# A change to a kernel

A Trainium2 kernel in raw Bass. Each change is traced through the code before it is run; then its result is given, and at the end why.

## The inputs

From the reference program:

~~~python
D_MODEL = 2048
BATCH = 1
SEQ = 256
DEPTH = 1
ATTN_WIDTH = D_MODEL // 2
ATTN_HEAD_DIM = 128
N_ATTN_HEADS = ATTN_WIDTH // ATTN_HEAD_DIM
SSM_WIDTH = D_MODEL - ATTN_WIDTH
SSM_HEAD_DIM = 64
N_SSM_HEADS = SSM_WIDTH // SSM_HEAD_DIM
N_SSM_GROUPS = 2
SSM_HEADS_PER_GROUP = N_SSM_HEADS // N_SSM_GROUPS
D_STATE = 128
SSM_CONV = 4
SSM_CHUNK = 256
SSM_CONV_CH = SSM_WIDTH + 2 * N_SSM_GROUPS * D_STATE
MOBA_BLOCK = 256
MOBA_TOPK = 3
MOBA_Q_CHUNK = 32
REL_BUCKETS = 32
REL_MAX_DIST = 128
FFN_DIM = 5632
FFN_CONV = 3
IN_COLS = 3 * ATTN_WIDTH + 2 * SSM_WIDTH + 2 * N_SSM_GROUPS * D_STATE + N_SSM_HEADS
EPS = 1e-6
D_MIX = D_MODEL
D_RWKV = D_MIX // 2
RWKV_HEAD = 64
RWKV_HEADS = D_RWKV // RWKV_HEAD
D_POOL = D_MIX - D_RWKV
POOL_WINDOWS = (2, 4, 8, 16)
N_POOL_GROUPS = len(POOL_WINDOWS)
POOL_GROUP = D_POOL // N_POOL_GROUPS
DECAY_LORA = max(32, int(round(1.8 * D_RWKV ** 0.5 / 32)) * 32)
AAA_LORA = max(32, int(round(1.8 * D_RWKV ** 0.5 / 32)) * 32)
def setup_inputs(seed=0):
    out = dict(first_inputs(seed))
    for name, value in second_inputs(seed + 1).items():
        if name != "x":
            out[name + "_2"] = value
    return out
def setup_inputs(seed=0):
    import zlib
    import numpy as np
    out = dict(_drawn_inputs(seed))
    spreads = {}
    factors = {'b_ada': 3.378,
     'norm_mix_g': 2.854,
     'attn_norm_g': 4.889,
     'conv_ssm_b': 8.0,
     'd_skip': 21.514,
     'ssm_norm_g': 4.38,
     'norm_ffn_g': 3.214,
     'conv_ffn_b': 8.0,
     'b_ada_2': 3.534,
     'w2_2': 2.808,
     'a0_2': 5.474,
     'ln_x_w_2': 5.15,
     'ln_x_b_2': 33.223,
     'pool_b_2': 21.428,
     'conv_b_2': 8.0,
     'pool_scale_2': 3.737,
     'norm2_g_2': 3.203}
    for name, (base, spread) in spreads.items():
        noise = np.random.default_rng([zlib.crc32(name.encode()), seed]).standard_normal(out[name].shape)
        drawn = base * np.exp(spread * noise) if base else spread * noise
        out[name] = jnp.asarray(drawn.astype(out[name].dtype))
    for name, factor in factors.items():
        out[name] = (out[name] * factor).astype(out[name].dtype)
    return out
~~~

## The kernel

This version passes the check below. Parts that the changes do not touch are left out, as marked.

~~~python
from contextlib import ExitStack
import numpy as np
import concourse.bass as bass
from concourse import mybir
F32 = mybir.dt.float32
F32R = mybir.dt.float32r
ALU = mybir.AluOpType
ACT = mybir.ActivationFunctionType
AX_X = mybir.AxisListType.X
P = 128
D = 2048
T = 256
KT = D // P
WIDTH = 1024
HT = WIDTH // P
# ... lines 16 to 32 left out
UNIT = 2048
# ... lines 34 to 56 left out
def slot_of(i, u0):
    return (u0 + i) % 4
# ... lines 59 to 87 left out
        return (i // (2 << m) == j // (2 << m)) & (i % (2 << m) >= (1 << m)) & (j % (2 << m) < (1 << m))
    def within(m):
        return np.where(i < CHUNK, m[:, :CHUNK], m[:, CHUNK:])
    put("low0", within(level(0)))
    put("up0", within(level(0).T))
    put("lev", np.concatenate([within(level(m)) for m in range(1, 6)], 1))
    put("strict_low", within(j < i))
    strict, incl = within(i < j), within(i <= j)
    put("mask3", np.concatenate([incl, strict, incl], 1))
    put("ident64", within(i == j))
    put("tri", i <= np.arange(T)[None, :])
    put("scan", np.broadcast_to(np.arange(T)[None, :] % CHUNK != 0, (P, T)))
    pos = np.arange(1, T + 1, dtype=np.float32)
    put("recip", np.broadcast_to(np.concatenate([1 / np.minimum(pos, w) for w in (2, 4, 8, 16)])[None], (P, 1024)))
    return c
def bucket_runs():
    d = np.arange(T)
    half = BUCKETS // 2
    large = half + (np.log(np.maximum(d, half).astype(np.float32) / half) / np.float32(np.log(MAX_DIST / half))
                    * half).astype(np.int32)
    b = np.where(d < half, d, np.minimum(large, BUCKETS - 1))
    return [(k, int(d[b == k][0]), int(d[b == k][-1])) for k in range(BUCKETS) if (b == k).any()]
class Steps:
    def __init__(self, eng, sem):
        self.eng, self.sem, self.off, self.k = eng, sem, 0, 0
    def add(self, ins):
        ins.then_inc(self.sem, 1)
        self.k += 1
    def settle(self):
        self.eng.wait_ge(self.sem, self.off + self.k)
    def link(self, ins):
        self.add(ins)
        self.settle()
def build_program(nc, a, out):
    with ExitStack() as ctx:
        def sem(name):
            return ctx.enter_context(nc.semaphore(name))
        def sb(stack, name, shape, dt=F32):
            return stack.enter_context(nc.sbuf_tensor(name, shape, dt))
# ... lines 127 to 133 stand in the diff
            rk_a = sb(under, "rk_a", [P, 4, T])
            y_raw = sb(under, "y_raw", [P, 4, T])
# ... lines 136 to 141 stand in the diff
        gain = sb(ctx, "gain", [P, KT])
        half_shift = sb(ctx, "half_shift", [P, 1])
        ident = sb(ctx, "ident", [P, P])
        ones = sb(ctx, "ones", [P, P])
        with ExitStack() as under:
# ... lines 147 to 152 stand in the diff
            first_raw = sb(s, "first_raw", [P, 4, D])
        with ExitStack() as s:
            hid_hi = sb(s, "hid_hi", [P, 2 * FFN_A, T], F32R)
# ... lines 156 to 162 stand in the diff
                logit_b = sb(under, "logit_b", [P, 4, 384])
                prob_t_b = sb(under, "prob_t_b", [P, 4, 384])
            xbc = sb(s, "xbc", [P, 12, T])
            z_ssm = sb(s, "z_ssm", [P, HT, T])
            qk = sb(s, "qk", [P, 16, T])
            v_tok = sb(s, "v_tok", [P, 2, WIDTH])
            tri = sb(s, "tri", [P, T])
            bias_row = sb(s, "bias_row", [HEADS, 384])
            relb = sb(s, "relb", [HEADS, BUCKETS])
# ... lines 172 to 178 stand in the diff
            with ExitStack() as t:
                dtcs = sb(t, "dtcs", [SSM_HEADS, 2, T])
# ... lines 181 to 187 stand in the diff
            rkv_b = sb(s, "rkv_b", [P, 6, T])
            v_a = sb(s, "v_a", [P, 2, T])
            wa_in = sb(s, "wa_in", [P, T])
            g_in = sb(s, "g_in", [P, 2, T])
            mu1 = sb(s, "mu1", [P, 27])
            ka1 = sb(s, "ka1", [P, HT])
            lora_g = sb(s, "lora_g", [P, 2, 2, P])
            wcon = sb(s, "wcon", [P, CCOL["tri"] - CCOL["head64"]])
            tmp_b = sb(s, "tmp_b", [P, 4, T])
            with ExitStack() as t:
                pool_w = sb(t, "pool_w", [P, 2, 4, T])
                pool_t2 = sb(t, "pool_t2", [P, HT, T])
                pool_t = sb(t, "pool_t", [P, HT, T])
                recip = sb(t, "recip", [P, 4, T])
                u_pool = sb(t, "u_pool", [P, HT, T])
            with ExitStack() as t:
                wk = [sb(t, f"wk{i}", [P, 6, T]) for i in range(2)]
                ar = [sb(t, f"ar{i}", [P, 2, T]) for i in range(2)]
                mats = [sb(t, f"mats{i}", [P, 4, 3, CHUNK]) for i in range(2)]
                n_low = [sb(t, f"n_low{i}", [P, 4, CHUNK]) for i in range(2)]
                inv = [sb(t, f"inv{i}", [P, 4, CHUNK]) for i in range(2)]
                inv_t = [sb(t, f"inv_t{i}", [P, 4, CHUNK]) for i in range(2)]
# ... lines 210 to 220 stand in the diff
        ada_loaded = [sem(f"ada_loaded{i}") for i in range(2)]
        par_in, c_in, c2_in, x_in, relb_in = sem("par_in"), sem("c_in"), sem("c2_in"), sem("x_in"), sem("relb_in")
        hi_ready, lo_ready = sem("hi_ready"), sem("lo_ready")
        units_used = sem("units_used")
        act_evac, dve_evac = sem("act_evac"), sem("dve_evac")
        ada_done, c_ready = sem("ada_done"), sem("c_ready")
        first_loaded = [sem(f"first_loaded{i}") for i in range(4)]
        dve_step = sem("dve_step")
        sq_ready, sq_used, var_ready, root_ready, rstd_ready = (
            sem("sq_ready"), sem("sq_used"), sem("var_ready"), sem("root_ready"), sem("rstd_ready"))
        n_t, n_hi, n_lo = sem("n_t"), sem("n_hi"), sem("n_lo")
        x_ready = sem("x_normed")
        hid_tap, hid_silu, hid_prod, hid_hi_s, hid_lo_s = (
            sem("hid_tap"), sem("hid_silu"), sem("hid_prod"), sem("hid_hi_ready"), sem("hid_lo_ready"))
        down_evac = sem("down_evac")
        stored = sem("stored")
        con_in, wkv_con_in, pool_in = sem("con_in"), sem("wkv_con_in"), sem("pool_in")
        bias_built, bias_out, bias_in = sem("bias_built"), sem("bias_out"), [sem(f"bias_in{b}") for b in range(2)]
        lora_wa_in, lora_g_in, x_out = sem("lora_wa_in"), sem("lora_g_in"), sem("x_out")
        x_back = [sem(f"x_back{i}") for i in range(3)]
        def pcol(name, j=0, n=1, rows=P):
            return par[0:rows, PCOL[name] + j:PCOL[name] + j + n]
        def at(t3, j):
            return t3[:, bass.ds(j, 1), :].rearrange("p a t -> p (a t)")
        def col(t2, j):
            return t2[:, bass.ds(j, 1)]
        def pc(name, j):
            return par[:, bass.ds(PCOL[name] + j, 1)]
        made = {}
        def S(name):
            if name not in made:
                made[name] = sem(name)
            return made[name]
        STATS = [16, 4, 4, 8, 16, 16, 16, 16, 16]
        sq_base = [sum(STATS[:i]) for i in range(len(STATS) + 1)]
        N_H1, N_SSM, N_ATT, N_F1, N_H2, N_POOL, N_RWKV, N_F2 = 0, 16, 24, 32, 48, 64, 72, 80
        def first_pair(q):
            return (SHIFT_M, SCALE_M)[q % 2] + q // 2
        def ada_after(pairs, i):
# ... lines 260 to 274 left out
        block = ctx.enter_context(nc.Block())
        @block.sync
        def _(sp):
            def load_w(u, slot, first=False):
                if not first:
                    sp.wait_ge(units_used, u - 1)
                src = a["w_stream"][bass.ds(u, 1)].rearrange("a p n -> p (a n)")
                sp.dma_start(w_raw[:, slot], src).then_inc(w_loaded[slot], 16)
# ... lines 283 to 366 left out
        def ssm_head(pe, mm, h):
# ... lines 368 to 372 left out
            mm(ps[rows, 1 + j % 2, 0:T], x_tok[:, 0, xs], lm[:, h % 4, 0:T], start=True, stop=False)
            mm(ps[rows, 1 + j % 2, P:T], x_tok[:, 1, xs], lm[:, h % 4, T:384], start=False,
# ... lines 375 to 397 left out
        def wkv_pe(pe, mm, pair, i):
# ... lines 399 to 416 left out
            for s, g, b in both:
                pe.wait_ge(S("kk_sq"), g + 1)
                mm(ps[:, b + 1, T:512], head64, wtmp[s][:, 3], start=True, stop=True).then_inc(S("kk_sum"), 1)
            pair(*units[2])
            pair(*units[3])
            for s, g, b in both:
                pe.wait_ge(S("rk"), g + 1)
                pe.wait_ge(S("v_tok"), g + 1)
                mm(ps[:, b + 2, 0:T], head64, wtmp[s][:, 3], start=True, stop=True).then_inc(S("rk_sum"), 1)
# ... lines 426 to 446 left out
            for m in range(5):
                for s, g, b in both:
                    NL = by_chunk(wtmp[s][:, 0])
# ... lines 450 to 477 left out
                for s, g, b in both:
                    YT = by_chunk(wtmp[s][:, 2])
# ... lines 480 to 490 left out
            for q in range(4):
                t, p = q // 2, slice(64 * (q % 2), 64 * (q % 2) + 64)
                tt = slice(64 * q, 64 * q + 64)
                for s, g, b in both:
                    if q == 0:
                        pe.wait_ge(S("inverted"), g + 1)
                        pe.wait_ge(S("mv"), g + 1)
# ... lines 498 to 526 left out
                for k, src, n in ((0, u_tok[s], 0), (1, tok[s][:, 2], 2)):
                    for t in range(2):
                        for h, p in enumerate(HALVES):
                            for e, rows in enumerate(HALVES):
                                last = mm(ps[rows, b + h, T + t * 64:T + t * 64 + 64], src[p, t, rows],
                                          mats[s][p, 2 * e + t, n, :], start=k == 0 and t == 0, stop=k == 1 and t == 1,
                                          skip_group_check=True)
                last.then_inc(S("y_mm"), 1)
            for s, g, b in both:
                pe.wait_ge(S("y"), g + 1)
                mm(ps[:, b + 1, 0:T], head64, wk[s][:, 0], start=True, stop=True).then_inc(S("y_sum"), 1)
            pe.wait_ge(lora_g_in, 16 * i + 16)
            for s, g, b in both:
                mm(ps[:, b + 2, 0:T], lora_g[:, s, 0, :], g_in[:, 0], start=True, stop=False)
                mm(ps[:, b + 2, 0:T], lora_g[0:32, s, 1, :], g_in[0:32, 1], start=False,
                   stop=True).then_inc(S("g_mm"), 1)
            for s, g, b in both:
                pe.wait_ge(S("y_sq"), g + 1)
                mm(ps[:, b + 1, T:512], head64, wtmp[s][:, 0], start=True, stop=True).then_inc(S("y_sq_sum"), 1)
            for u in units[6:]:
                pair(*u)
        @block.tensor
        def _(pe):
            mm = nc.tensor.matmul
            pe.nop().then_inc(units_used, 2)
            def stat(s, tiles=None, b=0):
                if s:
                    pe.wait_ge(var_ready, s)
                for k in tiles or range(STATS[s]):
                    q = sq_base[s] + k
                    pe.wait_ge(sq_ready, q + 1)
                    mm(bank(b), ones[:], tmp[:, q % 4], start=k == 0, stop=k == STATS[s] - 1).then_inc(sq_used, 1)
            def three(o, hi, lo, r_hi, r_lo, first, last, **kw):
                mm(o, hi, r_hi, start=first, stop=False, **kw)
                mm(o, hi, r_lo, start=False, stop=False, **kw)
                return mm(o, lo, r_hi, start=False, stop=last, **kw)
            def chunk(u0, e0, n0, kind, n_all=UNITS, i0=0):
                def body(c, par_):
                    pe.wait_ge(act_evac, c + (e0 + 1))
                    pe.wait_ge(dve_evac, c + (e0 + 1))
# ... lines 567 to 573 stand in the diff
                                last = three(bank(4 * par_ + i), w_h[:, w], w_l[:, w], h_hi[:, k], h_lo[:, k],
                                             k == 0, k == KT - 1)
                        elif kind == "cols":
                            for kk in range(4):
                                k = 4 * i + kk
                                for j in range(4):
                                    w = slice(kk * 512 + j * P, kk * 512 + j * P + P)
                                    last = three(bank(4 * par_ + j), w_h[:, w], w_l[:, w], h_hi[:, k],
                                                 h_lo[:, k], k == 0, k == KT - 1)
                        else:
                            for kk in range(4):
                                k = 4 * i + kk
                                w = slice(kk * 512, kk * 512 + 512)
                                for j in range(2):
                                    o, t = ps[:, 4 * par_ + j, :], slice(j * P, j * P + P)
                                    mm(o, h_hi[:, k, t], w_h[:, w], start=k == 0, stop=False)
                                    mm(o, h_lo[:, k, t], w_h[:, w], start=False, stop=False)
                                    last = mm(o, h_hi[:, k, t], w_l[:, w], start=False, stop=k == KT - 1)
                        last.then_inc(units_used, 1)
                return body
            def down(u0, hc0, e_next, n):
                pe.wait_ge(act_evac, e_next + 2)
                pe.wait_ge(dve_evac, e_next + 2)
                def body(b, first=False):
# ... lines 598 to 604 stand in the diff
                            last = three(o, w_h[:, w], w_l[:, w], at(hid_hi, 4 * b + i),
                                         at(hid_lo, 4 * b + i), first and i == 0 and j % 2 == 0, False,
                                         skip_group_check=True)
                        last.then_inc(units_used, 1)
                body(0, True)
                with pe.Fori(1, n // 4) as b:
                    body(b)
            def opens(n):
                pe.wait_ge(act_evac, n + 1)
                pe.wait_ge(dve_evac, n + 1)
            def pair(u, n, k0, first, n0=None, ks=(0, 8)):
# ... lines 616 to 622 stand in the diff
                    for j in range(2):
                        w = slice(k * 256 + j * P, k * 256 + j * P + P)
                        last = three(ps[:, n % 2, j * T:j * T + T], w_h[:, w], w_l[:, w], h_hi[:, k0 + k], h_lo[:, k0 + k],
                                     first and k == 0 and j == 0, False, skip_group_check=True)
                if ks[1] == 8:
                    last.then_inc(units_used, 1)
# ... lines 629 to 635 stand in the diff
                        pe.wait_ge(n_lo, N_H2 + k + 1)
                    w = slice(k * P, k * P + P)
                    last = three(o, w_h[:, w], w_l[:, w], h_hi[:, k], h_lo[:, k], k == 0, k == KT - 1)
                last.then_inc(units_used, 1)
            pe.wait_ge(con_in, 16)
            stat(0)
# ... lines 642 to 648 stand in the diff
                                 k == 0 and j % 2 == 0, False, skip_group_check=True)
                last.then_inc(units_used, 1)
            chunk(U_IN1, IN1, N_H1, "tile", i0=FIRST_IN1)(0, 0)
            chunk_runs(pe, 1, 6, IN1, chunk(U_IN1, IN1, N_H1, "cols"))
            chunk_runs(pe, 6, 8, IN1, chunk(U_IN1, IN1, N_H1, "tok"))
            pe.wait_ge(act_evac, OUT1 + 2)
            pe.wait_ge(dve_evac, OUT1 + 2)
            pe.wait_ge(S("decays"), 1)
            pe.wait_ge(con_in, 48)
            for j in range(4):
                last = nc.tensor.transpose(ps[:, 0, 16 * j:16 * j + 16], dtcs[:, j // 2, (j % 2) * P:(j % 2) * P + P],
                                           ident[0:16, 0:16])
            last.then_inc(S("dt_turned"), 1)
            pe.wait_ge(S("xbc_silu"), 3)
            for g in range(2):
                mm(ps[:, 1 + g, 0:256], xbc[:, 8 + g, 0:P], xbc[:, 10 + g, :], start=True, stop=True)
                last = mm(ps[:, 1 + g, 256:384], xbc[:, 8 + g, P:T], xbc[:, 10 + g, P:T], start=True, stop=True)
            last.then_inc(S("cb"), 1)
            for t in range(2):
                for j in range(8):
                    last = nc.tensor.transpose(ps[:, 3 + 2 * t + j // 4, (j % 4) * P:(j % 4) * P + P],
                                               xbc[:, j, t * P:t * P + P], ident[:])
            last.then_inc(S("x_turned"), 1)
            pe.wait_ge(S("x_tok"), 1)
            for h in range(SSM_HEADS):
                if h == 0:
                    pe.wait_ge(S("dt_tok"), 1)
                if h >= 4:
                    pe.wait_ge(S("decay_diff"), h - 3)
                mm(ps[:, 3 + h % 4, 0:T], ident[0:16, h:h + 1].to_broadcast([16, P]), dtcs[:, 1, :],
                   start=True, stop=True).then_inc(S("cs_rows"), 1)
                if h >= 3:
                    ssm_head(pe, mm, h - 3)
            for h in range(SSM_HEADS - 3, SSM_HEADS):
                ssm_head(pe, mm, h)
            stat(1)
            stat(2)
            pe.wait_ge(n_lo, N_ATT)
            for b in range(2):
# ... lines 688 to 698 left out
            for b in range(2):
                pe.wait_ge(S("prob_t"), b + 1)
                for i in range(4):
                    h = 4 * b + i
                    mm(ps[:, h, 0:T], v_tok[:, 0, h * P:h * P + P], prob_t[b][:, i, 0:T], start=True, stop=False)
                    last = mm(ps[:, h, P:T], v_tok[:, 1, h * P:h * P + P], prob_t[b][:, i, T:384], start=False, stop=True)
# ... lines 705 to 758 left out
        def wkv_act(act, A, hi_unit, evac, i):
# ... lines 760 to 771 left out
            for s, g, b in both:
                act.wait_ge(S("kk"), g + 1)
                A(wtmp[s][:, 3], wk[s][:, 3], ACT.Square).then_inc(S("kk_sq"), 1)
            act.wait_ge(dve_evac, rkv_chunk(i, 2)[0] + 3)
            if i == 3:
                act.nop().then_inc(act_evac, 16)
            for s, g, b in both:
                nc.scalar.copy(ar[s][:, 0], rkv_tile(i, 2, s)).then_inc(S("vc"), 1)
            hi_unit(units[2])
            for s, g, b in both:
                act.wait_ge(S("v_turned"), g + 1)
                nc.scalar.copy(tok[s][:, 2], ps[:, b + 2, T:512].rearrange("p (b t) -> p b t", b=2)).then_inc(S("v_tok"), 1)
            hi_unit(units[3])
            if i < 3:
                evac(i + 1, 0)
            for s, g, b in both:
                act.wait_ge(S("kk_floor"), g + 1)
                A(wtmp[s][:, 3], wtmp[s][:, 3], ACT.Ln, scale=float(2 ** LN_SHIFT)).then_inc(S("kk_ln"), 1)
            for s, g, b in both:
                act.wait_ge(S("kk_ln"), g + 1)
                A(wtmp[s][:, 3], wtmp[s][:, 3], ACT.Exp, scale=-0.5, bias=half_shift[:, 0:1]).then_inc(S("kk_rsqrt"), 1)
            for s, g, b in both:
                act.wait_ge(S("cs"), g + 1)
                A(wtmp[s][:, 1], wk[s][:, 1], ACT.Exp, scale=-EXPM05)
                A(wtmp[s][:, 2], wk[s][:, 1], ACT.Exp, scale=EXPM05)
                A(wtmp[s][:, 0], wtmp[s][:, 0], ACT.Exp, scale=-EXPM05).then_inc(S("decay_exps"), 1)
            for u in units[4:6]:
                hi_unit(u)
            if i < 3:
                evac(i + 1, 1)
            for m in range(5):
                for s, g, b in both:
                    act.wait_ge(S("half"), of(i, 5, m, s))
                    nc.scalar.copy(wtmp[s][:, 2], ps[:, b + 2, 0:T]).then_inc(S("yt"), 1)
                if m == 0:
                    for s, g, b in both:
                        act.wait_ge(S("tok_turned"), g + 1)
                        nc.scalar.copy(tok[s][:, 0:2], ps[:, b, :].rearrange("p (a b t) -> p a b t", a=2,
                                                                             b=2)).then_inc(S("tok"), 1)
                if m == 3:
                    hi_unit(after)
# ... lines 813 to 819 stand in the diff
                    act.wait_ge(S("u_mm"), of(i, 4, q, s))
                    nc.scalar.copy(u_tok[s][p, q // 2, :], ps[p, b, P:T]).then_inc(S("u"), 1)
            if i == 2:
                act.wait_ge(n_t, N_RWKV + 4)
                act.wait_ge(units_used, U_OUT2 + 2)
                nc.scalar.copy(h_hi[:, HT:KT], pool_raw[:]).then_inc(n_hi, 8)
            for s, g, b in both:
                act.wait_ge(S("y_mm"), g + 1)
                nc.scalar.copy(wk[s][:, 0], ps[:, b + 2, 0:T]).then_inc(S("y_states"), 1)
            for s, g, b in both:
                act.wait_ge(S("y_centred"), g + 1)
                A(wtmp[s][:, 0], wk[s][:, 0], ACT.Square).then_inc(S("y_sq"), 1)
            if i == 2:
                nc.scalar.copy(h_hi[:, 0:4], y_raw[:]).then_inc(n_hi, 4)
            for s, g, b in both:
                act.wait_ge(S("y_var"), g + 1)
                A(wtmp[s][:, 1], wtmp[s][:, 1], ACT.Ln).then_inc(S("y_ln"), 1)
            for s, g, b in both:
                act.wait_ge(S("y_ln"), g + 1)
                A(wtmp[s][:, 1], wtmp[s][:, 1], ACT.Exp, scale=-0.5).then_inc(S("y_rsqrt"), 1)
            if i >= 2:
                for s, g, b in both:
                    act.wait_ge(n_t, N_RWKV + g + 1)
                    nc.scalar.copy(h_hi[:, g], wtmp[s][:, 2]).then_inc(n_hi, 1)
        @block.scalar
        def _(act):
            A = nc.scalar.activation
            act.nop().then_inc(act_evac, 2)
            def hi(c, i, u0):
                if absent(c, i, u0):
# ... lines 850 to 861 stand in the diff
                act.wait_ge(n_lo, dst_free)
                for k, src in enumerate(tiles):
                    if down_done is not None and k % 4 == 0:
                        act.wait_ge(down_evac, down_done + k // 4 + 1)
                    q = sq_base[s] + k
                    if q >= 4:
                        act.wait_ge(sq_used, q - 3)
                    A(tmp[:, q % 4], src, ACT.Square).then_inc(sq_ready, 1)
            def root(s):
                act.wait_ge(var_ready, s + 1)
                A(rstd[:, s % 2], rstd[:, s % 2], ACT.Sqrt).then_inc(root_ready, 1)
            def norm(n0, dst, shifts):
                for k in range(len(shifts)):
                    act.wait_ge(n_t, n0 + k + 1)
                    A(h_hi[:, dst + k], tmp[:, (n0 + k) % 4], ACT.Identity, bias=shifts[k]).then_inc(n_hi, 1)
            def stream(u0, e0, c0, c1, evac, u_next):
                hi(c0, 2, u0)
                hi(c0, 3, u0)
                def body(c, par_):
                    hi(c, 0, u0)
                    hi(c, 1, u0)
                    evac[0](c - 1, 1 - par_)
                    hi(c, 2, u0)
                    evac[1](c - 1, 1 - par_)
                    hi(c, 3, u0)
                    evac[2](c - 1, 1 - par_)
                chunk_runs(act, c0 + 1, c1, e0, body)
                hi(0, 0, u_next)
                for f in evac:
                    f(c1 - 1, (e0 + c1 - 1) % 2)
                hi(0, 1, u_next)
            def none(c, par_):
                pass
            xs = [x[:, k] for k in range(KT)]
            zero = [pcol("zero")] * KT
            act.wait_ge(c_in, 16)
            A(ada_c[:], ada_c[:], ACT.Silu).then_inc(c_ready, 1)
            act.wait_ge(x_in, 16)
            stat(0, xs, 0)
# ... lines 901 to 908 left out
            act.wait_ge(units_used, U_QK + KT + 2)
            for e in range(2):
                nc.scalar.copy(qk[:, 8 * e:8 * e + 4].rearrange("p (b a) t -> p b (a t)", b=2),
                               ps[:, 4 * e:4 * e + 2, :]).then_inc(act_evac, 1)
            def in1_evac(c, par_):
                chunk_done(c, U_IN1)
                if c == 0:
                    act.wait_ge(units_used, U_IN1 + 7)
# ... lines 917 to 926 left out
                else:
                    o = 512 * (c - 6)
                    nc.scalar.copy(v_tok[:, 0, o:o + 512], ps[:, 4 * par_, :]).then_inc(act_evac, 1)
# ... lines 930 to 960 left out
            for b in range(2):
                act.wait_ge(S("probs_turned"), b + 1)
                nc.scalar.copy(prob_t[b][:], ps[:, 4 * b:4 * b + 4, 0:384]).then_inc(S("prob_t"), 1)
            for b in range(2):
                act.wait_ge(S("pv"), b + 1)
                nc.scalar.copy(qk[:, 4 * b:4 * b + 4], ps[:, 4 * b:4 * b + 4, 0:T]).then_inc(S("att_out"), 1)
# ... lines 967 to 974 left out
            def hidden(e0, u0, hc0, par_name):
# ... lines 976 to 985 left out
                def upper(c, par_):
                    act.wait_ge(hid_prod, c + (hc0 + 1))
                    nc.scalar.copy(hid_hi[:, bass.ds(2 * c, 2)], prod[:]).then_inc(hid_hi_s, 1)
# ... lines 989 to 1035 left out
            def lora_evac(tiles, c):
                act.wait_ge(units_used, U_LORA + tiles[-1] + 3)
# ... lines 1038 to 1041 left out
            def pool_evac(j):
                g, c = 3 - j, C_POOL + j
                act.wait_ge(units_used, U_POOL + 2 * j + 4)
                nc.scalar.copy(u_pool[:, 2 * g:2 * g + 2].rearrange("p a t -> p (a t)"), ps[:, c % 2, :]).then_inc(act_evac, 1)
            def rkv_evac(i, n):
                c, u = rkv_chunk(i, n)
                act.wait_ge(units_used, u + 4)
# ... lines 1049 to 1093 left out
        def wkv_dve(dve, steps, lo_unit, evac, add_half, i):
# ... lines 1095 to 1117 left out
            for s, g, b in both:
                tt(wtmp[s][:, 0], CS[s], LW[s], ALU.subtract).then_inc(S("cs"), 1)
# ... lines 1120 to 1122 left out
            for s, g, b in both:
                dve.wait_ge(S("kk_sum"), g + 1)
                ts(wtmp[s][:, 3], ps[:, b + 1, T:512], L2_FLOOR, None, ALU.max).then_inc(S("kk_floor"), 1)
# ... lines 1126 to 1132 left out
            for s, g, b in both:
                dve.wait_ge(S("kk_rsqrt"), g + 1)
                steps.add(tt(KK[s], KK[s], wtmp[s][:, 3], ALU.mult))
            steps.settle()
            for s, g, b in both:
                stt(out=wtmp[s][:, 3], in0=rkv_tile(i, 0, s), scalar=pcol("r_k", g), in1=KP[s], op0=ALU.mult,
# ... lines 1139 to 1143 left out
            for s, g, b in both:
                dve.wait_ge(S("decay_exps"), g + 1)
                dve.wait_ge(S("v_turned"), g + 1)
                stt(out=ar[s][:, 0], in0=KK[s], scalar=-1.0, in1=wtmp[s][:, 0], op0=ALU.mult, op1=ALU.mult)
                tt(ar[s][:, 1], rkv_tile(i, 0, s), wtmp[s][:, 1], ALU.mult)
                steps.add(V.tensor_copy(wc[s][:], wtmp[s][:, 1].rearrange("p (q t) -> p q t", t=CHUNK)[:, :, CHUNK - 1]))
                tt(BT[s], BT[s], wtmp[s][:, 2], ALU.mult)
                dve.wait_ge(S("rk"), g + 1)
                tt(KP[s], KP[s], wtmp[s][:, 2], ALU.mult).then_inc(S("tilded"), 1)
# ... lines 1153 to 1174 left out
            each(lambda s, g, b: tt(by_chunk(wtmp[s][:, 0]), n_low[s][:], all4(wk_const("lev")), ALU.mult))
# ... lines 1176 to 1183 left out
            for m in range(5):
                for s, g, b in both:
                    dve.wait_ge(S("doubled"), of(i, 5, m, s))
                    last = tt(inv_t[s][:], inv_t[s][:], by_chunk(ps[:, b + 1, 0:T]), ALU.add)
                    if m < 4:
                        steps.add(last)
                        steps.settle()
                        tt(by_chunk(wtmp[s][:, 0]), n_low[s][:], all4(wk_const("lev", j=m + 1)), ALU.mult).then_inc(S("n_lev"), 1)
# ... lines 1192 to 1199 left out
            for q in range(4):
                p = slice(64 * (q % 2), 64 * (q % 2) + 64)
                for s, g, b in both:
                    if q == 0:
                        dve.wait_ge(S("mv"), g + 1)
                    dve.wait_ge(S("rhs_mm"), of(i, 4, q, s))
                    tt(rhs[s][p], ps[p, b:b + 2, 0:64], mv[s][p, q // 2], ALU.add).then_inc(S("rhs"), 1)
# ... lines 1207 to 1221 left out
            for s, g, b in both:
                dve.wait_ge(S("y_sum"), g + 1)
                stt(out=LW[s], in0=ps[:, b + 1, 0:T], scalar=-1.0 / 64, in1=LW[s], op0=ALU.mult,
                    op1=ALU.add).then_inc(S("y_centred"), 1)
            if i == 2:
                dve.wait_ge(n_hi, N_POOL + 8)
                tt(h_lo[:, HT:KT], pool_raw[:], h_hi[:, HT:KT].bitcast(F32), ALU.subtract).then_inc(n_lo, 8)
            for s, g, b in both:
                dve.wait_ge(S("y_sq_sum"), g + 1)
                ts(wtmp[s][:, 1], ps[:, b + 1, T:512], 1.0 / 64, GN_EPS, ALU.mult, ALU.add).then_inc(S("y_var"), 1)
            if i == 2:
                dve.wait_ge(n_hi, N_RWKV + 4)
                tt(h_lo[:, 0:4], y_raw[:], h_hi[:, 0:4].bitcast(F32), ALU.subtract).then_inc(n_lo, 4)
            for s, g, b in both:
                dve.wait_ge(S("y_rsqrt"), g + 1)
                steps.add(stt(out=wtmp[s][:, 2], in0=LW[s], scalar=pcol("ln_w", g), in1=wtmp[s][:, 1], op0=ALU.mult,
                              op1=ALU.mult))
            steps.settle()
            each(lambda s, g, b: stt(out=wtmp[s][:, 2], in0=wtmp[s][:, 2], scalar=pcol("ln_b", g), in1=BON[s],
                                     op0=ALU.add, op1=ALU.add))
            for s, g, b in both:
                dve.wait_ge(S("g_mm"), g + 1)
                dst = y_raw[:, g] if i < 2 else wtmp[s][:, 2]
                tt(dst, wtmp[s][:, 2], ps[:, b + 2, 0:T], ALU.mult).then_inc(n_t, 1)
            for s, g, b in both:
                dve.wait_ge(n_t, N_RWKV + g + 1)
                if i >= 2:
                    dve.wait_ge(n_hi, N_RWKV + g + 1)
                    tt(h_lo[:, g], wtmp[s][:, 2], h_hi[:, g].bitcast(F32), ALU.subtract).then_inc(n_lo, 1)
                    dve.wait_ge(n_lo, N_RWKV + g + 1)
                dve.nop().then_inc(S("wk_free"), 1)
        @block.vector
        def _(dve):
            V = nc.vector
            stt, ts, tt = V.scalar_tensor_tensor, V.tensor_scalar, V.tensor_tensor
            steps = Steps(dve, dve_step)
            dve.nop().then_inc(dve_evac, 2)
            def lo(c, i, u0):
                if absent(c, i, u0):
# ... lines 1261 to 1270 stand in the diff
                dve.wait_ge(ada_loaded[slot], 8 * pair - 8 * slot - 8 * (ADA_FIRST - 2))
                ada_sum(pair, ada_raw[:, slot])
            def ada_sum(pair, rows):
                stt(out=rows, in0=rows, scalar=1.0, in1=ada_c[:], op0=ALU.mult, op1=ALU.mult,
                    accum_out=col(mod, pair)).then_inc(ada_done, 1)
            def first_ada(q):
                dve.wait_ge(first_loaded[q % 4], 16 * (q // 4 + 1))
                ada_sum(first_pair(q), first_raw[:, q % 4])
            def mod_bias(m0, n):
                dve.wait_ge(ada_done, m0 + n)
                steps.link(tt(mod[:, m0:m0 + n], mod[:, m0:m0 + n], pcol("b_ada", m0, n), ALU.add))
            def var(s, width, b=0):
                dve.wait_ge(sq_used, sq_base[s + 1])
                ts(rstd[:, s % 2], bank(b), 1.0 / width, EPS, ALU.mult, ALU.add).then_inc(var_ready, 1)
            def inverse(s):
                dve.wait_ge(root_ready, s + 1)
                V.reciprocal(rstd[:, s % 2], rstd[:, s % 2]).then_inc(rstd_ready, 1)
                dve.wait_ge(rstd_ready, s + 1)
            def norm(n0, s, src, gains, shifts, dst):
                for k0 in range(0, len(src), 4):
                    dve.wait_ge(n_lo, n0 + k0)
                    for k in range(k0, k0 + 4):
                        stt(out=tmp[:, (n0 + k) % 4], in0=src[k], scalar=gains[k], in1=rstd[:, s % 2], op0=ALU.mult,
                            op1=ALU.mult).then_inc(n_t, 1)
                    for k in range(k0, k0 + 4):
                        dve.wait_ge(n_hi, n0 + k + 1)
                        stt(out=h_lo[:, dst + k], in0=tmp[:, (n0 + k) % 4], scalar=shifts[k],
                            in1=h_hi[:, dst + k].bitcast(F32), op0=ALU.add, op1=ALU.subtract).then_inc(n_lo, 1)
            def gains_of(scale0, name):
                mod_bias(scale0 - KT, 2 * KT)
                steps.link(stt(out=gain[:], in0=mod[:, scale0:scale0 + KT], scalar=1.0, in1=pcol(name, 0, KT),
                               op0=ALU.add, op1=ALU.mult))
                return [gain[:, k:k + 1] for k in range(KT)]
            def finish(c, e0, evac, u_next):
                lo(0, 0, u_next)
                for f in evac:
                    f(c, (e0 + c) % 2)
                lo(0, 1, u_next)
            def stream(u0, e0, c0, c1, evac, p0, pairs, u_next=None):
# ... lines 1310 to 1349 left out
            for k in range(KT):
# ... lines 1351 to 1365 left out
                stt(out=h_lo[:, k], in0=tmp[:, k % 4], scalar=mod[:, m], in1=h_hi[:, k].bitcast(F32), op0=ALU.add,
                    op1=ALU.subtract).then_inc(n_lo, 1)
            lo(0, FIRST_IN1, U_IN1)
            dve.wait_ge(units_used, U_QK + KT + 2)
# ... lines 1370 to 1426 left out
            for c in range(8):
                for i in range(4):
# ... lines 1429 to 1432 left out
                    if c == 1 and i == 2:
                        dve.wait_ge(units_used, U_IN1 + 7)
# ... lines 1435 to 1450 left out
            for t in range(2):
                for f in range(2):
                    last = tt(x_tok[:, t, 512 * f:512 * f + 512].rearrange("p (h v) -> p h v", h=8),
                              ps[:, 3 + 2 * t + f, :].rearrange("p (h v) -> p h v", h=8),
                              dt_tok[:, t, 8 * f:8 * f + 8].unsqueeze(2).to_broadcast([P, 8, 64]), ALU.mult)
            last.then_inc(S("x_tok"), 1)
            def decay_diff(h):
# ... lines 1458 to 1460 left out
                for t in range(2):
                    last = ts(lm[:, h % 4, 256 * t:256 + 128 * t], ps[:, 3 + h % 4, 128 * t:T],
                              dt_tok[:, 2 + t, h:h + 1], 0.0, ALU.subtract, ALU.min)
# ... lines 1464 to 1495 left out
            for b in range(2):
# ... lines 1497 to 1507 left out
                for q, (o, n) in enumerate(((0, T), (T, P))):
                    last = tt(logit[b][:, :, o:o + n], logit[b][:, :, o:o + n],
                              att_m[b][:, 4 * q:4 * q + 4].unsqueeze(2).to_broadcast([P, 4, n]), ALU.subtract)
# ... lines 1511 to 1522 left out
            var(3, WIDTH)
# ... lines 1524 to 1533 left out
            def hidden(e0, hc0, par_name):
# ... lines 1535 to 1546 left out
                def product(c, par_):
                    dve.wait_ge(hid_silu, c + (hc0 + 1))
                    tt(prod[:], silu_g[:], conv_y[:, par_, 2:4], ALU.mult).then_inc(hid_prod, 1)
                def rest(c, par_):
                    dve.wait_ge(hid_hi_s, c + (hc0 + 1))
                    tt(hid_lo[:, bass.ds(2 * c, 2)], prod[:], hid_hi[:, bass.ds(2 * c, 2)].bitcast(F32),
                       ALU.subtract).then_inc(hid_lo_s, 1)
                return (taps, product, rest)
            def down(u0, n, gate0, p0, pairs, e_next, done, u_next=None):
# ... lines 1556 to 1572 left out
                dve.wait_ge(units_used, u0 + n + 2)
# ... lines 1574 to 1635 left out
            def pool_group(j):
# ... lines 1637 to 1647 left out
                tt(u_pool[:, k], dst[:, k], u_pool[:, k], ALU.subtract).then_inc(S("pool_means"), 1)
# ... lines 1649 to 1656 left out
            def add_half(j):
                dve.wait_ge(units_used, U_OUT2 + j + 3)
# ... lines 1659 to 1729 left out
        def _(pool):
# ... lines 1731 to 1741 left out
            def load_ada(pair, slot):
                pool.wait_ge(ada_done, pair - 1)
                src = a["ada_stream"][bass.ds(pair, 1)].rearrange("a p n -> p (a n)")
                G.dma_start(ada_raw[:, slot], src).then_inc(ada_loaded[slot], 16)
# ... lines 1746 to 1756 left out
def _units(w):
    k, n = w.shape
    return w.reshape(k // 512, 4, P, n // 512, 512).transpose(3, 0, 2, 1, 4).reshape(-1, P, UNIT)
def _pair_units(w):
    k, n = w.shape
    return w.reshape(k // 1024, 8, P, n // 256, 256).transpose(3, 0, 2, 1, 4).reshape(-1, P, UNIT)
def _tile_units(w):
    full = np.zeros((D, 512), w.dtype)
    full[:, :w.shape[1]] = w
    return full.reshape(KT, P, 4, P).transpose(2, 1, 0, 3).reshape(4, P, UNIT)
# ... lines 1767 to 1770 left out
def lay_out(i):
# ... lines 1772 to 1778 left out
    stream = ([w_in[:, :2048].reshape(KT, P, D), _tile_units(w_in[:, 5632:])[:4 - FIRST_IN1], _units(w_in[:, 3072:4096]),
# ... lines 1780 to 1784 left out
              + [_pair_units(i["w_out_2"][0][WIDTH:]), _pair_units(i["w_out_2"][0][:WIDTH])]
# ... lines 1786 to 1812 left out
    lora_wa = np.concatenate([i["w2_2"][0], i["a2_2"][0]]).reshape(P, HT, P).transpose(1, 0, 2)
    lora_g = np.zeros((2 * P, WIDTH), np.float32)
# ... lines 1815 to 1837 left out
~~~

## The check

Each version is built for the chip and then run in the instruction-level simulator with its race detector on. The run must end, and the outputs must be finite and agree with the reference within bounds. A version can fail by a data race, a semaphore race, a deadlock, NaN or inf, wrong values, a read of memory that it has not written, or a refusal by the build. The simulator fills memory that was never written with NaN and refuses most reads of bytes that still belong to an earlier tile.

## Change 1, to the kernel above

~~~diff
--- before.py
+++ after.py
@@ -127,7 +127,7 @@
         with ExitStack() as under:
             w_lo = sb(under, "w_lo", [P, 4, UNIT], F32R)
         w_raw = sb(ctx, "w_raw", [P, 4, UNIT])
-        w_hi = sb(ctx, "w_hi", [P, 2, UNIT], F32R)
+        w_hi = sb(ctx, "w_hi", [P, 4, UNIT], F32R)
         ada_raw = sb(ctx, "ada_raw", [P, 2, D])
         ada_c = sb(ctx, "ada_c", [P, D])
         with ExitStack() as under:
@@ -136,6 +136,10 @@
             pool_raw = sb(under, "pool_raw", [P, HT, T])
         x = sb(ctx, "x", [P, KT, T])
         h_hi = sb(ctx, "h_hi", [P, KT, T], F32R)
+        with ExitStack() as under:
+            x_tok = sb(under, "x_tok", [P, 2, WIDTH])
+        with ExitStack() as under:
+            prob_t_a = sb(under, "prob_t", [P, 4, 384])
         h_lo = sb(ctx, "h_lo", [P, KT, T], F32R)
         par = sb(ctx, "par", [P, NPAR])
         mod = sb(ctx, "mod", [P, 2 * MODS])
@@ -147,6 +151,8 @@
             scan_m = sb(under, "scan_m", [P, T])
             lora_wa = sb(under, "lora_wa", [P, 2, P])
         rstd = sb(ctx, "rstd", [P, 2, T])
+        with ExitStack() as under:
+            prod = sb(under, "prod", [P, 2, T])
         tmp = sb(ctx, "tmp", [P, 4, T])
         ps = ctx.enter_context(nc.psum_tensor("ps", [P, 8, 512], F32))
         with ExitStack() as s:
@@ -156,7 +162,6 @@
             hid_lo = sb(s, "hid_lo", [P, 2 * FFN_A, T], F32R)
             conv_y = sb(s, "conv_y", [P, 2, 4, T])
             silu_g = sb(s, "silu_g", [P, 2, T])
-            prod = sb(s, "prod", [P, 2, T])
         with ExitStack() as s:
             with ExitStack() as under:
                 bias_b = sb(under, "bias_b", [P, 4, T])
@@ -172,7 +177,7 @@
             with ExitStack() as t:
                 bias = [sb(t, "bias", [P, 4, T]), bias_b]
                 logit = [sb(t, "logit", [P, 4, 384]), logit_b]
-                prob_t = [sb(t, "prob_t", [P, 4, 384]), prob_t_b]
+                prob_t = [prob_t_a, prob_t_b]
                 att_m = [sb(t, f"att_m{b}", [P, 8]) for b in range(2)]
                 att_s = [sb(t, f"att_s{b}", [P, 8]) for b in range(2)]
                 att_r = [sb(t, f"att_r{b}", [P, 8]) for b in range(2)]
@@ -181,7 +186,6 @@
                 dt_tok = sb(t, "dt_tok", [P, 4, SSM_HEADS])
                 with ExitStack() as v:
                     sp_w = sb(v, "sp_w", [SSM_HEADS, 5, T])
-                x_tok = sb(t, "x_tok", [P, 2, WIDTH])
                 cb_t = sb(t, "cb_t", [P, 2, 384])
                 lm = sb(t, "lm", [P, 4, 384])
         with ExitStack() as s:
@@ -210,11 +214,11 @@
                 tok = [sb(t, f"tok{i}", [P, 3, 2, P]) for i in range(2)]
                 u_tok = [sb(t, f"u_tok{i}", [P, 2, P]) for i in range(2)]
                 wc = [sb(t, f"wc{i}", [P, 4]) for i in range(2)]
-                mv = [sb(t, f"mv{i}", [P, 2, 2, 64]) for i in range(2)]
                 rhs = [sb(t, f"rhs{i}", [P, 2, 64]) for i in range(2)]
                 state = [sb(t, f"state{i}", [P, 64]) for i in range(2)]
                 state_w = [sb(t, f"state_w{i}", [P, 64]) for i in range(2)]
         wtmp = [tmp, tmp_b]
+        mv = [t[:, 1].rearrange("p (a b v) -> p a b v", a=2, b=2) for t in wtmp]
         x_kept = nc.dram_tensor("x_kept", [P, KT, T], F32, kind="Internal")
         scratch = nc.dram_tensor("bias_rows", [HEADS, 384], F32, kind="Internal")
         w_loaded = [sem(f"w_loaded{i}") for i in range(4)]
@@ -567,7 +571,7 @@
                     for i in range(i0, 4):
                         pe.wait_ge(lo_ready, 4 * c + (u0 + i + 1))
                         pe.wait_ge(n_lo, min(n0 + (16 if kind == "tile" else 4 * i + 4), n_all))
-                        w_h, w_l = w_hi[:, slot_of(i, u0) % 2], w_lo[:, slot_of(i, u0)]
+                        w_h, w_l = w_hi[:, slot_of(i, u0)], w_lo[:, slot_of(i, u0)]
                         if kind == "tile":
                             for k in range(KT):
                                 w = slice(k * P, k * P + P)
@@ -598,7 +602,7 @@
                     for i in range(4):
                         pe.wait_ge(hid_lo_s, 2 * b + (hc0 + i // 2 + 1))
                         pe.wait_ge(lo_ready, 4 * b + (u0 + i + 1))
-                        w_h, w_l = w_hi[:, slot_of(i, u0) % 2], w_lo[:, slot_of(i, u0)]
+                        w_h, w_l = w_hi[:, slot_of(i, u0)], w_lo[:, slot_of(i, u0)]
                         for j in range(16):
                             w = slice(j * P, j * P + P)
                             o = ps[:, j // 2, (j % 2) * T:(j % 2) * T + T]
@@ -616,7 +620,7 @@
                 if first and ks[0] == 0:
                     opens(n)
                 pe.wait_ge(lo_ready, u + 1)
-                w_h, w_l = w_hi[:, u % 2], w_lo[:, u % 4]
+                w_h, w_l = w_hi[:, u % 4], w_lo[:, u % 4]
                 for k in range(*ks):
                     if n0 is not None:
                         pe.wait_ge(n_lo, n0 + k + 1)
@@ -629,7 +633,7 @@
             def lora_tile(i):
                 u = U_LORA + i
                 pe.wait_ge(lo_ready, u + 1)
-                w_h, w_l = w_hi[:, u % 2], w_lo[:, u % 4]
+                w_h, w_l = w_hi[:, u % 4], w_lo[:, u % 4]
                 o = ps[:, (C_LORA + i // 2) % 2, (i % 2) * T:(i % 2) * T + T]
                 for k in range(KT):
                     if i == 0:
@@ -642,7 +646,7 @@
             for k in range(KT):
                 pe.wait_ge(n_lo, N_H1 + k + 1)
                 pe.wait_ge(lo_ready, U_QK + k + 1)
-                w_h, w_l = w_hi[:, k % 2], w_lo[:, k % 4]
+                w_h, w_l = w_hi[:, k % 4], w_lo[:, k % 4]
                 for j in range(16):
                     w = slice(j * P, j * P + P)
                     last = three(ps[:, j // 2, (j % 2) * T:(j % 2) * T + T], w_h[:, w], w_l[:, w], h_hi[:, k], h_lo[:, k],
@@ -813,7 +817,7 @@
                 if m == 2:
                     for s, g, b in both:
                         act.wait_ge(S("mv_mm"), g + 1)
-                        nc.scalar.copy(mv[s][:].rearrange("p a b v -> p (a b v)"), ps[:, b, 0:T]).then_inc(S("mv"), 1)
+                        nc.scalar.copy(wtmp[s][:, 1], ps[:, b, 0:T]).then_inc(S("mv"), 1)
             for q in range(4):
                 p = slice(64 * (q % 2), 64 * (q % 2) + 64)
                 for s, g, b in both:
@@ -850,12 +854,13 @@
                     return
                 slot = slot_of(i, u0)
                 act.wait_ge(w_loaded[slot], 16 * c + 16 * ((u0 + i) // 4 + 1))
-                act.wait_ge(units_used, 4 * c + (u0 + i + 1))
-                nc.scalar.copy(w_hi[:, slot % 2], w_raw[:, slot]).then_inc(hi_ready, 1)
+                act.wait_ge(units_used, 4 * c + (u0 + i - 1))
+                nc.scalar.copy(w_hi[:, slot], w_raw[:, slot]).then_inc(hi_ready, 1)
             def hi_unit(u):
                 act.wait_ge(w_loaded[u % 4], 16 * (u // 4 + 1))
-                act.wait_ge(units_used, u + 1)
-                nc.scalar.copy(w_hi[:, u % 2], w_raw[:, u % 4]).then_inc(hi_ready, 1)
+                if u >= 4:
+                    act.wait_ge(units_used, u - 1)
+                nc.scalar.copy(w_hi[:, u % 4], w_raw[:, u % 4]).then_inc(hi_ready, 1)
             def chunk_done(c, u0):
                 act.wait_ge(units_used, 4 * c + (u0 + 4 + 2))
             def stat(s, tiles, dst_free, down_done=None):
@@ -1261,10 +1266,10 @@
                     return
                 slot = slot_of(i, u0)
                 dve.wait_ge(hi_ready, 4 * c + (u0 + i + 1))
-                tt(w_lo[:, slot], w_raw[:, slot], w_hi[:, slot % 2].bitcast(F32), ALU.subtract).then_inc(lo_ready, 1)
+                tt(w_lo[:, slot], w_raw[:, slot], w_hi[:, slot].bitcast(F32), ALU.subtract).then_inc(lo_ready, 1)
             def lo_unit(u):
                 dve.wait_ge(hi_ready, u + 1)
-                tt(w_lo[:, u % 4], w_raw[:, u % 4], w_hi[:, u % 2].bitcast(F32), ALU.subtract).then_inc(lo_ready, 1)
+                tt(w_lo[:, u % 4], w_raw[:, u % 4], w_hi[:, u % 4].bitcast(F32), ALU.subtract).then_inc(lo_ready, 1)
             def chunk_done(c, u0):
                 dve.wait_ge(units_used, 4 * c + (u0 + 4 + 2))
             def ada(pair, slot):
~~~

### Trace

1. Hunks in order.
 - `w_hi` goes from 2 to 4 slots of 8 KiB.
 - `x_tok` (8 KiB) and `prob_t_a` (6 KiB) are each allocated and released just before `h_lo`, so both lie over its first tiles (1 KiB a tile): 0..7 and 0..5.
 - `prod` (2 KiB) is released just before `tmp`, so it lies over `tmp[:, 0:2]`.
 - The old `prod`, `prob_t` and `x_tok` allocations go; later buffers in those blocks move down.
 - `mv` becomes a view of `wtmp[s][:, 1]`.
 - PE reads `w_hi` by slot modulo 4 in five places.
 - ACT writes `mv` through `wtmp[s][:, 1]`.
 - `hi`/`hi_unit` write four slots and wait for `units_used` two lower.
 - `lo`/`lo_unit` read the four-slot index.

2. Does the weaker wait still protect a `w_hi` slot? `pe.nop().then_inc(units_used, 2)` makes the count 2+n after n units. Unit u reuses the slot of unit u-4, whose last matmul brings the count to 2+(u-3) = u-1, and `act.wait_ge(units_used, u - 1)` is exactly that. For u=0..3 the slots are fresh and no wait is needed. For u=4 the value is 3, unit 0 done. For u=17, say, it is 16, unit 13 done, slot 1. In `hi`, `4 * c + (u0 + i - 1)` is the same number. The other reader of slot u-4 is the DVE subtraction, and PE used unit u-4 only after `lo_ready`. The slot is free.

3. Do all users agree on the slot? The writer uses `slot_of(i, u0)` or `u % 4`; DVE and all five PE reads use the same. A chunk moves the unit by 4, so the slot does not change with c. The first loop uses `k % 4` after `lo_ready >= U_QK + k + 1`. They agree.

4. `w_lo` lies on `w_raw`. Could it be overwritten early by the looser ACT wait? The load itself waits `units_used, u - 1`, and `lo` waits `hi_ready`, which follows the copy that read `w_raw`. Lowering a wait adds no cycle, so no deadlock comes from here.

5. Did the stronger ACT wait silently order something else? PSUM evacuations carry their own waits: `chunk_done`, `units_used, u + 4`, `U_POOL + 2 * j + 4`, `U_LORA + ...`. The write of `h_hi[:, HT:KT]` has `units_used, U_OUT2 + 2`. The norm writes of `h_hi` follow `n_t`, which follows `var`'s `sq_used`, incremented by PE after its earlier matmuls, and the Trainium skill's TensorE page states that matmuls complete in program order. No printed access leaned on the old value.

6. `x_tok` over `h_lo` tiles 0..7. The DVE writes read the transposes in PSUM, so they follow `x_turned`, issued by PE after all input chunks that read `h_lo`; the exact wait line is left out, but the transposes could not be read without it. The readers are `ssm_head` matmuls for heads 0..15. The next `h_lo` write is the SSM norm, behind `var`, whose `sq_used` comes from `stat(1)`, which PE issues after `ssm_head(pe, mm, 15)`. Both ends are held.

7. `prob_t_a` over tiles 0..5. ACT writes it after `act.wait_ge(S("probs_turned"), b + 1)`; PE is then beyond all SSM heads, so `x_tok` is dead. PE reads it for heads 0..3 after `S("prob_t")`. The attention norm writes `h_lo` only after `var(3, WIDTH)`, whose statistics need `att_out`, after `pv`. One question remains: the SSM norm has already put eight tiles in `h_lo` (`pe.wait_ge(n_lo, N_ATT)`). If those were tiles 0..7, `prob_t_a` would destroy them. The `dst` argument is in lines left out. The second half's layout puts its first stream in 0..7 and the other in `HT:KT`, and the reference's column widths name attention first; that suggests 8..15 for SSM, but no printed line settles it.

8. `prod` over `tmp[:, 0:2]`. The last users before a hidden phase are the norm's ACT read and DVE read. DVE waits `n_hi` for every tile, PE waits `n_lo`, then `hid_silu` gates `tt(prod[:], ...)`. On the way out, `rest` reads `prod` and increments `hid_lo_s`; PE's `down` waits for it, and the next Square into `tmp` waits `down_evac`. Between trips, the `hid_silu` wait orders `product(c)` after `rest(c-1)` on DVE, and ACT's `upper(c-1)` precedes it through `hid_hi_s`. The prior contents are fully overwritten before reading. Closed.

9. `mv` over `wtmp[s][:, 1]`. Who else holds plane 1? `decay_exps` writes it; DVE reads it for `ar[s][:, 1]` and `wc`; `y_var` next writes it. ACT writes `mv` at m=2, after `half` for m=2, which needs DVE's `n_lev` from later DVE work than those reads. The rhs trips q=0..3 read `mv[s][p, q // 2]`; `y_var` follows `y_sq_sum`, which depends on the solved u and hence on the last rhs. The uses in between are of other planes: plane 0 for `n_lev` and `y_sq`, plane 2 for `yt`. Shape: 256 columns seen as (2, 2, 64), the same order as the flattened old copy. DVE's add has one PSUM and one SBUF input, within the PSUM page's limit of one PSUM tensor input.

10. Shifted aliases: `sp_w` (5 KiB) once lay under `x_tok`; now it lies under `cb_t` (3 KiB) and the start of `lm`. `cb_t` is made from the `cb` product and `lm` from `cs_rows`, both issued by PE after `pe.wait_ge(S("decays"), 1)`. The last reads of `sp_w` are left out, but `decays` marks the finished `dtcs`.

11. `bias` (offset 0..4095 of its block) now covers part of `cb_t` (2304..5375) besides `dtcs` and `dt_tok`. Its load's wait is left out. It already had to follow the last `cs_rows` and `decay_diff`; whether it also follows the last `cb_t` read is unseen. `logit` and the `att_*` tiles are written after PE scores, behind `n_lo >= N_ATT`, so after SSM.

12. Space: `w_hi` adds 16 KiB, offset by 14 KiB in the SSM/attention blocks and 2 KiB each in FFN and WKV. `NPAR` and `FFN_A` are not printed, so the total cannot be formed; the sections come out near one another, as in a layout sized to fit.

13. Weighing: no printed line gives a fault. The riskiest access is `prob_t_a` on `h_lo`, held by `probs_turned` before and `var(3, WIDTH)` after, with the SSM tile positions unseen; next come the `bias` load and the space total. The forecast is a pass.

Verdict before the run: it passes the check (chance of passing: 77 in 100).

### Result

The version passed the check. It also gave the right result on a Trainium2 chip.

## Why change 1 passed

A near version read memory that it had not written, or went out of bounds:

~~~text
RuntimeError: Attempt to read data for sbuf tensor lora_wa (id: 26) accessed memory that's potentially conflicting with
  - mv1 (line 126, 
~~~

From that version to this one:

~~~diff
--- before.py
+++ after.py
@@ -151,6 +151,4 @@
             scan_m = sb(under, "scan_m", [P, T])
             lora_wa = sb(under, "lora_wa", [P, 2, P])
-        with ExitStack() as under:
-            mv = [sb(under, f"mv{i}", [P, 2, 2, 64]) for i in range(2)]
         rstd = sb(ctx, "rstd", [P, 2, T])
         with ExitStack() as under:
@@ -221,4 +219,5 @@
                 state_w = [sb(t, f"state_w{i}", [P, 64]) for i in range(2)]
         wtmp = [tmp, tmp_b]
+        mv = [t[:, 1].rearrange("p (a b v) -> p a b v", a=2, b=2) for t in wtmp]
         x_kept = nc.dram_tensor("x_kept", [P, KT, T], F32, kind="Internal")
         scratch = nc.dram_tensor("bias_rows", [HEADS, 384], F32, kind="Internal")
@@ -819,5 +818,5 @@
                     for s, g, b in both:
                         act.wait_ge(S("mv_mm"), g + 1)
-                        nc.scalar.copy(mv[s][:].rearrange("p a b v -> p (a b v)"), ps[:, b, 0:T]).then_inc(S("mv"), 1)
+                        nc.scalar.copy(wtmp[s][:, 1], ps[:, b, 0:T]).then_inc(S("mv"), 1)
             for q in range(4):
                 p = slice(64 * (q % 2), 64 * (q % 2) + 64)
~~~

The place that could most easily break is the new home of `mv`, `wtmp[s][:, 1]`. DVE's last early reads of that plane, for `ar[s][:, 1]` and `wc`, stand before the inversion loop. ACT writes `mv` only at `m == 2`, after `act.wait_ge(S("half"), of(i, 5, m, s))` and `act.wait_ge(S("mv_mm"), g + 1)`. The `rhs` adds read it next. The plane is written again for `y_var` only after `dve.wait_ge(S("y_sq_sum"), g + 1)`. So the plane is idle for the whole life of `mv`.

The near version gave `mv` tiles of its own in an `under` block right after the one holding `scan_m` and `lora_wa`. That block had been released, so both started at one address: `mv0` (1024 bytes) on `scan_m`, `mv1` on `lora_wa`, and `rstd` over all of it. `lora_wa` is still needed in the same WKV phase, so its read met bytes last held by `mv1`, as the message says. The message names the two tensors; the load and read lines of `lora_wa` are not printed, so which of its reads was refused is not shown. The line `mv = [t[:, 1].rearrange(` removes that overlap. The rule comes from the code's allocation order and the message.

The trace in hindsight. The forecast was right. Step 9 decided it: plane 1 is dead from the `wc` copy to `y_var`. Step 12 is false: "offset by 14 KiB in the SSM/attention blocks". `x_tok` (8 KiB) and `prob_t` (6 KiB) left two separate blocks that share one address range, so the savings do not add; each block falls by its own amount, 8 or 6 KiB, against 16 KiB of growth. Steps 6, 9, 10 and 11 lean partly on waits in left-out lines, and step 7 guessed at the SSM tile positions. The pass settles, for the checked run, the doubts over `prob_t_a` on `h_lo`, the `bias` load over `cb_t`, and the space total.

To carry over. When a buffer is moved onto an address shared through released allocations, list every tensor that covers any of its bytes and check that none is live between the buffer's first write and last read. A plane of a temporary that is idle in that span is safe only if its last read before and its next write after are both ordered by waits or explicit drains.
